# A change to a kernel

A Trainium2 kernel in raw Bass. Each change is traced through the code before it is run; then its result is given, and at the end why.

## The inputs

From the reference program:

~~~python
D_MODEL = 1024
BATCH = 1
SEQ = 1024
DEPTH = 1
DEC_BATCH = 8
DEC_SEQ = 4
PAST_LEN = 1024
PAGE_SIZE = 128
POOL_WIDTH = D_MODEL // 2
POOL_WINDOWS = (2, 4, 8, 16)
POOL_GROUP = POOL_WIDTH // len(POOL_WINDOWS)
POOL_HIST = max(POOL_WINDOWS) - 1
ATTN_WIDTH = D_MODEL - POOL_WIDTH
HEAD_DIM = 64
N_HEADS = ATTN_WIDTH // HEAD_DIM
IDX_HEADS = 4
IDX_DIM = 64
TOPK_MAX = 256
Q_BLOCK = 128
D_FF = 4 * D_MODEL
NORM_EPS = 1e-6
NEG_INF = -1e30
IN_SPLITS = (POOL_WIDTH, ATTN_WIDTH, ATTN_WIDTH, ATTN_WIDTH,
             IDX_HEADS * IDX_DIM, IDX_DIM, IDX_HEADS)
IN_WIDTH = sum(IN_SPLITS)
kernel_name = 'hymba_pool_dsa_hybrid_step'
_drawn_inputs = setup_inputs
def setup_inputs(seed: int = 0) -> dict:
    key = jax.random.key(seed)
    ks = jax.random.split(key, 20)
    n_pages = PAST_LEN // PAGE_SIZE
    n_used = DEC_BATCH * n_pages
    n_pool = (n_used * 5) // 4
    f32 = jnp.float32
    nrm = lambda k, s, sc=1.0: jax.random.normal(k, s, f32) * sc
    page_table = jax.random.permutation(ks[7], n_pool)[:n_used].reshape(DEC_BATCH, n_pages).astype(jnp.int32)
    return {
        'x_prompt': nrm(ks[0], (BATCH, SEQ, D_MODEL)),
        'x_sample': nrm(ks[1], (DEC_BATCH, DEC_SEQ, D_MODEL)),
        'cache_k': nrm(ks[2], (DEPTH, n_pool, PAGE_SIZE, N_HEADS, HEAD_DIM)),
        'cache_v': nrm(ks[3], (DEPTH, n_pool, PAGE_SIZE, N_HEADS, HEAD_DIM)),
        'cache_kidx': nrm(ks[4], (DEPTH, n_pool, PAGE_SIZE, IDX_DIM)),
        'state_pool': nrm(ks[5], (DEPTH, DEC_BATCH, POOL_HIST, POOL_WIDTH)),
        'page_table': page_table,
        'ln1': 1.0 + nrm(ks[8], (DEPTH, D_MODEL), 0.1),
        'w_in': nrm(ks[9], (DEPTH, D_MODEL, IN_WIDTH), D_MODEL ** -0.5),
        'w_pool': nrm(ks[10], (DEPTH, len(POOL_WINDOWS), POOL_GROUP, POOL_GROUP), POOL_GROUP ** -0.5),
        'pool_scale': 1.0 + nrm(ks[11], (DEPTH, POOL_WIDTH), 0.1),
        'w_out': nrm(ks[12], (DEPTH, D_MODEL, D_MODEL), D_MODEL ** -0.5),
        'ln2': 1.0 + nrm(ks[13], (DEPTH, D_MODEL), 0.1),
        'w_ff1': nrm(ks[14], (DEPTH, D_MODEL, D_FF), D_MODEL ** -0.5),
        'w_ff2': nrm(ks[15], (DEPTH, D_FF, D_MODEL), D_FF ** -0.5),
        'ln_f': 1.0 + nrm(ks[16], (D_MODEL,), 0.1),
    }
def setup_inputs(seed=0):
    import zlib
    import numpy as np
    out = dict(_drawn_inputs(seed))
    spreads = {}
    factors = {}
    for name, (base, spread) in spreads.items():
        noise = np.random.default_rng([zlib.crc32(name.encode()), seed]).standard_normal(out[name].shape)
        drawn = base * np.exp(spread * noise) if base else spread * noise
        out[name] = __import__('jax').numpy.asarray(drawn.astype(out[name].dtype))
    for name, factor in factors.items():
        out[name] = (out[name] * factor).astype(out[name].dtype)
    return out
~~~

## The kernel

This version passes the check below. Parts that the changes do not touch are left out, as marked.

~~~python
import concourse.bass as bass
from concourse import mybir
from contextlib import ExitStack
def hymba_pool_dsa_step(nc, x_prompt, x_sample, cache_k, cache_v, cache_kidx, state_pool, page_table,
                        ln1, w_in, w_pool, pool_scale, w_out, ln2, w_ff1, w_ff2, ln_f,
                        y_prompt, y_sample, k_prompt, v_prompt, kidx_prompt, pool_prompt,
                        k_sample, v_sample, kidx_sample, pool_sample):
    F = mybir.dt.float32
    R = mybir.dt.float32r
    I = mybir.dt.int32
    BF = mybir.dt.bfloat16
    U8 = mybir.dt.uint8
    ALU = mybir.AluOpType
    ACT = mybir.ActivationFunctionType
    P = 128
    NP, D = x_prompt.shape[1], x_prompt.shape[2]
    NB, TS = x_sample.shape[0], x_sample.shape[1]
    NS = NB * TS
    T = NP + NS
    KC = D // P
    H, DH = cache_k.shape[3], cache_k.shape[4]
    PAGE = cache_k.shape[2]
    NPG = page_table.shape[1]
# ... lines 24 to 27 left out
    HIST = state_pool.shape[2]
    IH = (w_in.shape[2] - PW - 3 * AW - DI) // (DI + 1)
    DFF = w_ff1.shape[2]
# ... lines 31 to 33 left out
    NT = NP // P + 1
    QB = NP // P
    TG = [(0, 384), (384, 384), (768, T - 768)]
# ... lines 37 to 39 left out
    SK = NPG * PAGE + NS
    G = 2
    BG = NB // G
# ... lines 43 to 55 left out
    N_QI, N_KI, N_U, N_V, N_K, N_Q = 0, 2, 3, 3 + C4, 3 + 2 * C4, 3 + 3 * C4
    N_OUT = 3 + 4 * C4
    N_FF = N_OUT + KC
    FG = 4
    NG = DFF // (FG * P)
    HT, ST, HK = T // 2, T // 4, KC // 2
# ... lines 62 to 67 stand in the diff
    xs_d = x_sample.rearrange("b t d -> (b t) d")
    win = w_in[0].rearrange("(k p) n -> p k n", p=P)
# ... lines 70 to 75 stand in the diff
    kp_o = k_prompt[0, 0].rearrange("(t p) h d -> p t (h d)", p=P)
# ... lines 77 to 85 left out
    with ctx:
        base = (nc.sbuf_base + 31) // 32 * 32
        def at(name, off, shape, dt):
            return nc.alloc_sbuf_tensor_at(name, shape, dt, offset=base + off, align_bytes=16)
        A_X = 0
        A_Q = A_X + 2 * KC * T * 4
        A_K = A_Q + C4 * T * 4
        A_V = A_K + C4 * T * 4
        A_M = A_V + NT * AW * 4
        A_T = A_M + (moff[QB] + T) * 4
        A_W = A_T + KC * T * 4
        A_S = A_W + 6 * KC * P * 4
        XN = KC * T * 4
# ... lines 99 to 143 left out
        UT = 16 + NS
# ... lines 145 to 162 left out
        pageT = at("pageT", A_V, [P, 2, BG, C4, PAGE], F)
        assert 2 * PB <= (NT - 1) * AW * 4
# ... lines 165 to 167 left out
        sprobT = at("sprobT", A_M + (C4 * NB * HQ + G * SK) * 4, [P, G, NPG + 1, P], F)
# ... lines 169 to 176 stand in the diff
        t_hi = {n: at(f"hi_{n}", A_V + 2 * j * TH, [P, HK, HT], R) for n, j in t_at.items()}
# ... lines 178 to 198 stand in the diff
        small = [A_S]
# ... lines 200 to 210 left out
        lnfc = sm("lnfc", [P, KC])
# ... lines 212 to 253 left out
        def take(name, b):
            plan[name] = (b, uses[b])
            uses[b] += 1
# ... lines 257 to 347 left out
        for i, g in first_tiles:
            take(("up", i, g), 3 * (i % 2) + g)
        bp, yp, xp_, dp = (6, 7), (1, 2), (4, 5), (0, 3)
        for pr in range(NPR):
            for name, pair in zip(PRODS, (bp, yp, xp_, dp, bp, dp, bp)):
# ... lines 353 to 362 stand in the diff
            take(("last", q), q % LT)
        for g in range(2):
            take(("ssqy", g), 7)
            for t in range(*TT[g]):
                for i in range(2):
                    take(("yT", t, i), 4 + (2 * t + i) % 3)
# ... lines 369 to 371 left out
        def sem(name):
            return ctx.enter_context(nc.semaphore(name))
        full = [sem(f"bank{b}_full") for b in range(8)]
        free = [sem(f"bank{b}_free") for b in range(8)]
        s_const, s_ident = sem("const_loaded"), sem("ident_made")
# ... lines 377 to 384 left out
        s_w = [sem(f"weights_loaded{s}") for s in range(2)]
        s_whi, s_wlo = sem("weights_high"), sem("weights_low")
        s_wha = sem("weights_high_by_scalar")
# ... lines 388 to 393 left out
        s_wq, s_ws = sem("head_weights"), sem("sample_weights")
# ... lines 395 to 401 stand in the diff
        s_sm = sem("sample_masked")
# ... lines 403 to 441 left out
        s_fs, s_hh, s_fl = sem("mlp_square"), sem("hidden_high"), sem("hidden_low")
        s_t12, s_tf, s_th, s_tl = sem("half_gained"), sem("half_sums"), sem("half_sums_high"), sem("half_sums_low")
        s_raw = [sem(f"pair_weights{i}") for i in range(4)]
        s_ws_, s_shi, s_slo = sem("weight_sums"), sem("sum_high"), sem("sum_low")
# ... lines 446 to 452 stand in the diff
        def wait_full(eng, name):
            b, u = plan[name]
            eng.wait_ge(full[b], u + 1)
            return bank[b]
        def wait_evac(eng, name):
            b, u = plan[name]
            eng.wait_ge(free[b], u + 1)
        def begin(pe, name):
            b, u = plan[name]
            if u:
                pe.wait_ge(free[b], u)
            return bank[b]
        def fullof(name):
            return full[plan[name][0]]
        def freeof(name):
            return free[plan[name][0]]
# ... lines 469 to 486 left out
        def _(sp):
            def x_rows(t):
                src = xp[t] if t < NT - 1 else xs_d
# ... lines 490 to 522 left out
            def unit_load(i):
                src, g, p = (ck, cv)[i // (G * NPG)], i // NPG % G, i % NPG
# ... lines 525 to 548 left out
            for i in range(2 * G * NPG):
# ... lines 550 to 559 left out
                if i == 30:
                    up_load(0, 0, N_FF, 0)
                unit_load(i)
# ... lines 563 to 569 stand in the diff
                dst = w_raw[n % 2][:, :].rearrange("p (k n) -> p k n", k=FG)
                sp.dma_start(dst, wf2[s, i]).then_inc(s_w[n % 2], 16)
            for i in range(2, FG):
                up_load(0, i, N_FF, 0)
            for pr in range(NPR):
                if pr == 0:
                    sp.wait_ge(s_wlo, N_FF + FG)
# ... lines 577 to 579 left out
                else:
                    sp.wait_ge(s_slo, 7 * (pr - 1))
                for c in range(2):
# ... lines 583 to 615 stand in the diff
                dst, src = (yp_o[t], yrow[:, t, :]) if t < NT - 1 else (ys_o, ysrow[:, :])
                sp.dma_start(dst, src).then_inc(s_yo, 16)
        @block.gpsimd
        def _(pool):
            def split(n, last_use):
                pool.wait_ge(s_w[n % 2], 16 * (n // 2 + 1))
                if last_use is not None:
                    pool.wait_ge(*last_use)
                for i in range(WQ):
                    c = slice(i * WP, i * WP + WP)
                    nc.gpsimd.tensor_tensor(w_hi[n % 2][:, c], w_raw[n % 2][:, c], zero_w[:, 0:WP], ALU.add).then_inc(s_whi, 1)
# ... lines 627 to 640 left out
            zero_w = zero[:, 0:1].broadcast_to([P, KC * P])
            WQ = 4
# ... lines 643 to 804 left out
            def ff_split(n, last_use, low_use=None):
                pool.wait_ge(s_w[n[0] % 2], n[1])
                pool.wait_ge(*last_use)
                if n[0] in act_high:
                    pool.wait_ge(s_wha, act_high.index(n[0]) + 1)
                else:
                    nc.gpsimd.tensor_tensor(w_hi[n[0] % 2][:, :], w_raw[n[0] % 2][:, :], zero_w, ALU.add).then_inc(s_whi, 1)
                    pool.wait_ge(s_whi, n[2])
                if low_use is not None:
                    pool.wait_ge(*low_use)
                nc.gpsimd.tensor_tensor(w_lo[n[0] % 2][:, :], w_raw[n[0] % 2][:, :],
                                        w_hi[n[0] % 2][:, :].bitcast(F), ALU.subtract).then_inc(s_wlo, 1)
            def block_no(n):
                return n, 16 * (n // 2 + 1), (WQ - 1) * N_FF + n + 1 - len([x for x in act_high if x < n])
            def after_tile(name):
                b, u = plan[name]
                return full[b], u + 1
# ... lines 822 to 832 left out
            for pr in range(NPR):
                a11, a12, a21, a22 = [a_part(pr, c, h) for c in range(2) for h in range(2)]
# ... lines 835 to 839 left out
                pool.wait_ge(s_slo, 7 * pr + 2)
                nc.gpsimd.tensor_tensor(a21, a22, a21, ALU.subtract).then_inc(s_ws_, 1)
                pool.wait_ge(s_ws_, 4 * pr + 2)
                nc.gpsimd.tensor_tensor(a11, a21, a11, ALU.add).then_inc(s_ws_, 1)
                sum_low(pr, 2, a21)
                pool.wait_ge(s_ws_, 4 * pr + 3)
                pool.wait_ge(s_slo, 7 * pr + 3)
                nc.gpsimd.tensor_tensor(a21, a12, a21, ALU.subtract).then_inc(s_ws_, 1)
                sum_low(pr, 3, a11)
                sum_low(pr, 4, a12)
# ... lines 850 to 875 stand in the diff
            act.dma_start(pages[0:1, :], page_table.rearrange("b p -> (b p)").rearrange("(a n) -> a n", a=1)).then_inc(s_page, 16)
            act.dma_start(g1[:, :], ln1[0].rearrange("(k p) -> p k", p=P), allow_slow_non_contiguous=True).then_inc(s_gain, 16)
# ... lines 878 to 1203 left out
            def sum_high(blk):
# ... lines 1205 to 1210 left out
                part, half, sums = ((0, 0, 0), (1, 0, 1), (1, 0, 2), (0, 0, 3), (0, 1, 0), (1, 1, 0), (1, 0, 4))[i]
                act.wait_ge(s_raw[2 * (pr % 2) + part], 16 * (pr // 2 + 1))
                if sums:
                    act.wait_ge(s_ws_, 4 * pr + sums)
                src = wr[2 * (pr % 2) + part][:, P * HK * half:P * HK * (half + 1)].rearrange("p (k n) -> p k n", k=HK)
                nc.scalar.activation(hn_hi[:, 0:HK, c], src, ACT.Copy).then_inc(s_shi, 1)
            def w_high(n, tile=None):
                act.wait_ge(s_w[n % 2], 16 * (n // 2 + 1))
                if tile is not None:
                    wait_full(act, tile)
# ... lines 1221 to 1238 stand in the diff
            w_high(N_FF + 2, ("up", 0, 2))
# ... lines 1240 to 1255 left out
            for n in range(7 * NPR):
                pr, name = n // 7, PRODS[n % 7]
                if n + 4 < 7 * NPR:
                    sum_high(n + 4)
                if name == "P1":
                    if pr:
                        act.wait_ge(s_cmb, 10 * pr - 4)
# ... lines 1263 to 1278 stand in the diff
                dst = yrow[:, t, 0:512] if t < NT - 1 else ysrow[:, 0:512]
                act.wait_ge(s_rs, 5 * (6 + t // 3 + 1))
                nc.scalar.activation(dst, ps[0:rows[t], :], ACT.Identity, scale=nrm[0:rows[t], 4, t:t + 1]).then_inc(freeof(name), 1)
            for q, (g, i, m) in enumerate(last_tiles):
                e, (t0, w) = 2 * i + m, TG[g]
# ... lines 1284 to 1304 left out
        def _(dve):
# ... lines 1306 to 1717 left out
            def combine(pr, name):
# ... lines 1719 to 1723 left out
                        nc.vector.tensor_tensor(u24[s], ps[:, 0:ST], c1[s], ALU.add).then_inc(freeof(("P6", pr, s)), 1)
# ... lines 1725 to 1727 left out
                        nc.vector.tensor_tensor(u3[s], ps[:, 0:ST], u24[s], ALU.add).then_inc(freeof(("P7", pr, s)), 1)
                if name == "P5":
                    for s in range(2):
                        wait_evac(dve, ("P7", pr, s))
                        ps = wait_full(dve, ("P5", pr, s))
                        nc.vector.tensor_tensor(u24[s], u24[s], ps[:, 0:ST], ALU.subtract).then_inc(s_cmb, 1)
                    for s in range(2):
                        dve.wait_ge(s_cmb, 10 * pr + 1 + s)
                        ps = bank[plan[("P5", pr, s)][0]]
                        nc.vector.tensor_tensor(ps[:, 0:ST], u3[s], ps[:, 0:ST], ALU.subtract).then_inc(s_cmb, 1)
                if name in ("P2", "P4", "P3"):
                    other = {"P2": c1, "P4": u3, "P3": u24}[name]
                    for s in range(2):
                        ps = wait_full(dve, (name, pr, s))
# ... lines 1742 to 1756 stand in the diff
            half_sums(1)
# ... lines 1758 to 1770 left out
            for pr in range(NPR):
# ... lines 1772 to 1786 stand in the diff
                dve.wait_ge(s_ysq, q + 1)
# ... lines 1788 to 1790 left out
                nc.vector.tensor_tensor(v, v, ysqt[:, q % 2, 0:w], ALU.add).then_inc(s_ysa, 1)
            def y_out(t):
# ... lines 1793 to 1795 left out
                nc.vector.tensor_scalar(dst, ps[0:rows[t], :], nrm[0:rows[t], 4, t:t + 1], None, ALU.mult).then_inc(freeof(name), 1)
# ... lines 1797 to 1802 left out
                nc.vector.tensor_tensor(v, ps[:, 0:w], v, ALU.add).then_inc(freeof(("last", q)), 1)
# ... lines 1804 to 1814 left out
        def _(pe):
            pe.wait_ge(s_ident, 6 + IH)
            def mm(out, lhsT, rhs, start, stop):
                return nc.tensor.matmul(out, lhsT, rhs, start=start, stop=stop)
# ... lines 1819 to 1827 left out
            def three(ps, a_hi, a_lo, b_hi, b_lo, first, end):
                mm(ps, a_hi, b_hi, first, False)
                mm(ps, a_hi, b_lo, False, False)
                return mm(ps, a_lo, b_hi, False, end)
# ... lines 1832 to 2199 left out
            def up_tile(n, i, g):
                wh = w_hi[n % 2][:, :].rearrange("p (k n) -> p k n", k=KC)
                wl = w_lo[n % 2][:, :].rearrange("p (k n) -> p k n", k=KC)
# ... lines 2203 to 2212 left out
            def product(pr, i):
                name, blk = PRODS[i], 7 * pr + i
                c = slice(HT + P * (blk % 4), HT + P * (blk % 4) + P)
                wh, wl = hn_hi[:, 0:HK, c], hn_lo[:, 0:HK, c]
                bh, bl = halves[name]
                pe.wait_ge(s_slo, blk + 1)
                for s in range(2):
                    ps = begin(pe, (name, pr, s))
                    v = slice(ST * s, ST * s + ST)
                    for k in range(HK):
# ... lines 2223 to 2259 stand in the diff
                    pe.wait_ge(s_nl, KC * (g + 1))
                up_tile(N_FF + i, i, g)
# ... lines 2262 to 2271 left out
            for pr in range(NPR):
                for i in range(7):
# ... lines 2274 to 2281 stand in the diff
                pe.wait_ge(s_ysa, (KC - 1) * (g + 1))
                for t in range(*TT[g]):
                    last = mm(ps[:, t - 3 * g:t - 3 * g + 1], ysq[:, P * t:P * t + P], ones[:, 0:1], True, True)
                last.then_inc(fullof(("ssqy", g)), 1)
            def y_T(t, i):
                ps = begin(pe, ("yT", t, i))
                pe.wait_ge(s_yg, KC * (t // 3) + 4 * i + 4)
                for k in range(4):
# ... lines 2290 to 2298 stand in the diff
                    y_sums(g - 1)
# ... lines 2300 to 2312 stand in the diff
            y_sums(2)
# ... lines 2314 to 2341 left out
~~~

## The check

Each version is built for the chip and then run in the instruction-level simulator with its race detector on. The run must end, and the outputs must be finite and agree with the reference within bounds. A version can fail by a data race, a semaphore race, a deadlock, NaN or inf, wrong values, a read of memory that it has not written, or a refusal by the build. The simulator fills memory that was never written with NaN and refuses most reads of bytes that still belong to an earlier tile.

## Change 1, to the kernel above

~~~diff
--- before.py
+++ after.py
@@ -62,6 +62,12 @@
     NPR = (DFF // P - FG) // 2
     PRODS = ["P1", "P7", "P6", "P5", "P2", "P4", "P3"]
     QUADS = {"P5": (0, 1, 1), "P2": (1, 0, 0), "P4": (2, 1, 0), "P3": (3, 0, 1)}
+    KH = 4
+    SG = (DFF // P - 2 * FG) // (2 * KH)
+    DPRODS = ["P1", "P2", "P5", "P3", "P6", "P7", "P4"]
+    NQ = 7 * SG
+    MP = KC // 2
+    NCF = 8 * MP
     in_cols = ([QI0, QI0 + P, KI0] + [U0 + P * c for c in range(C4)] + [V0 + P * c for c in range(C4)]
                + [K0 + P * c for c in range(C4)] + [Q0 + P * c for c in range(C4)])
     xp = x_prompt[0].rearrange("(t p) d -> t p d", p=P)
@@ -70,6 +76,7 @@
     wout = w_out[0].rearrange("(k p) n -> p k n", p=P)
     wf1 = w_ff1[0].rearrange("(k p) (g c n) -> g c p k n", p=P, c=FG, n=P)
     wf2 = w_ff2[0].rearrange("(g k p) (b n) -> g b p k n", k=FG, p=P, n=2 * P)
+    wf2k = w_ff2[0].rearrange("(f p) n -> p f n", p=P)
     ck = cache_k[0].rearrange("n t h d -> n t (h d)")
     cv = cache_v[0].rearrange("n t h d -> n t (h d)")
     cki = cache_kidx[0]
@@ -169,8 +176,8 @@
         assert C4 * NB * HQ + G * SK <= moff[QB] and C4 * NB * HQ + G * (SK + (NPG + 1) * P) <= moff[QB] + T
         acc = at("acc", A_Q, [P, KC, T], F)
         HS = FG * T * 4
-        hid_hi = [at(f"hid_hi{i}", A_V + 2 * i * HS, [P, FG, T], R) for i in range(2)]
-        hid_lo = [at(f"hid_lo{i}", A_V + (2 * i + 1) * HS, [P, FG, T], R) for i in range(2)]
+        hid_hi = at("hid_hi", A_V, [P, FG, T], R)
+        hid_lo = at("hid_lo", A_V + HS, [P, FG, T], R)
         stg = at("stg", A_V + 4 * HS, [P, 3, HT], F)
         TH = HK * HT * 4
         t_at = {"T2": 0, "T1": 1, "T3": 2, "T4": 3}
@@ -178,21 +185,40 @@
         t_lo = {n: at(f"lo_{n}", A_V + (2 * j + 1) * TH, [P, HK, HT], R) for n, j in t_at.items()}
         t_f = {n: at(f"f_{n}", A_V + (2 * j + 1) * TH, [P, HK, HT], F) for n, j in t_at.items()}
         hid_d = nc.dram_tensor("hidden_dram", (DFF // P, P, T), F, kind="Internal").ap()
-        hraw = [at("hraw0", A_V + 2 * HS, [P, FG, T], F), at("hraw1", A_X + XN, [P, FG, T], F),
-                at("hraw2", A_X + XN + HS, [P, FG, T], F)]
-        yrow = at("yrow", A_V, [P, NT - 1, D], F)
+        hraw = at("hraw", A_V + 2 * HS, [P, FG, T], F)
+        BQ, AQ = KH * HT * 4, KH * MP * P * 4
+        b_q = {n: at(n, A_X + j * BQ, [P, KH, HT], F) for j, n in enumerate(("b11", "b21", "b12", "b22"))}
+        a_q = {n: at(n, o, [P, KH, MP * P], F) for n, o in (("a11", A_X + 6 * BQ), ("a22", A_X + 6 * BQ + AQ),
+                                                          ("a12", A_V + 2 * HS), ("a21", A_V + 2 * HS + AQ))}
+        A_O0, A_O1 = A_V + 2 * HS + 2 * AQ, A_V + HS
+        bo_hi = [at(f"bo_hi{i}", o, [P, KH, HT], R) for i, o in enumerate((A_X + 4 * BQ, A_V))]
+        bo_lo = [at(f"bo_lo{i}", o + BQ, [P, KH, HT], R) for i, o in enumerate((A_X + 4 * BQ, A_V))]
+        ao_hi = [at(f"ao_hi{i}", o, [P, KH, MP * P], R) for i, o in enumerate((A_O0, A_O1))]
+        ao_lo = [at(f"ao_lo{i}", o + AQ, [P, KH, MP * P], R) for i, o in enumerate((A_O0, A_O1))]
+        SB = HT * 4
+        spots = [A_V + 2 * HS + 4 * AQ + i * SB for i in range(3)] + [A_W + i * SB for i in range(9)]
+        sums = {(n, i): at(f"{n}_sum{i}", spots[4 * j + i], [P, HT], F)
+                for j, n in enumerate(("P1", "P6", "P7")) for i in range(MP)}
+        assert 6 * BQ + 2 * AQ <= 2 * XN and 2 * BQ <= HS * 2 and 2 * AQ <= HS
+        assert 2 * HS + 4 * AQ + 3 * SB <= 4 * HS + 3 * HT * 4
+        hlast = at("hlast", A_X + 2 * BQ, [P, FG, T], F)
+        hl_hi = at("hl_hi", A_V, [P, FG, T], R)
+        hl_lo = at("hl_lo", A_X, [P, FG, T], R)
+        wl_raw = [at(f"wl_raw{i}", A_V + 2 * HS + i * KC * P * 4, [P, KC * P], F) for i in range(FG)]
+        yrow = at("yrow", A_V + 2 * HS, [P, NT - 1, D], F)
+        assert (NT - 1) * D * 4 <= 4 * AQ
         ysrow = at("ysrow", A_V + 4 * HS, [NS, D], F)
-        assert (NT - 1) * D * 4 <= 2 * HS and D * 4 <= 3 * HT * 4 and A_V + 4 * HS + 3 * HT * 4 <= A_W
+        assert D * 4 <= 3 * HT * 4 and A_V + 4 * HS + 3 * HT * 4 <= A_W
         WB = KC * P * 4
         w_raw = [at(f"w_raw{s}", A_W + s * WB, [P, KC * P], F) for s in range(2)]
         w_hi = [at(f"w_hi{s}", A_W + (2 + s) * WB, [P, KC * P], R) for s in range(2)]
         w_lo = [at(f"w_lo{s}", A_W + (4 + s) * WB, [P, KC * P], R) for s in range(2)]
         u_sb = [at(f"u_sb{i}", A_W + (5 - i) * WB, [P, HT], F) for i in range(2)]
         wr = w_raw + [at(f"wr{2 + s}", A_W + (2 + s) * WB, [P, KC * P], F) for s in range(2)]
-        wl_hi = [at(f"wl_hi{i}", A_X + 2 * i * WB, [P, KC * P], R) for i in range(FG)]
-        wl_lo = [at(f"wl_lo{i}", A_X + (2 * i + 1) * WB, [P, KC * P], R) for i in range(FG)]
-        ygT = at("ygT", A_X + XN, [P, KC, T], F)
-        assert 2 * FG * WB <= XN
+        wl_at = [A_X + 6 * BQ, A_X + 6 * BQ + 2 * WB, A_O1, A_O1 + 2 * WB]
+        wl_hi = [at(f"wl_hi{i}", o, [P, KC * P], R) for i, o in enumerate(wl_at)]
+        wl_lo = [at(f"wl_lo{i}", o + WB, [P, KC * P], R) for i, o in enumerate(wl_at)]
+        ygT = at("ygT", A_X + 2 * BQ, [P, KC, T], F)
         ysqt = at("ysqt", A_W + 2 * WB, [P, 2, TG[0][1]], F)
         ysq = at("ysq", A_W + 4 * WB, [P, NT * P], F)
         act_high = (N_FF + 2, N_FF + 3, N_FF + FG + 1,)
@@ -353,10 +379,13 @@
                 for s in range(2):
                     take((name, pr, s), pair[s])
             bp, yp, dp = yp, dp, bp
-        for gi in range(NG - 1):
-            for m in range(KC):
-                for g in range(3):
-                    take(("dn", gi, m, g), 3 * (m % 2) + g)
+        for m in range(KC):
+            for g in range(3):
+                take(("dn", 0, m, g), 3 * (m % 2) + g)
+        for q in range(NQ):
+            for i in range(MP):
+                for h in range(2):
+                    take(("ds", q, i, h), 2 * ((MP * q + i + 3) % 4) + h)
         LT = 4
         last_tiles = [(g, i, m) for g in range(3) for i in range(FG) for m in range(2)]
         for q in range(len(last_tiles)):
@@ -395,7 +424,7 @@
         s_relu = sem("score_relu")
         s_diag = sem("scores_causal")
         s_mask01 = sem("plain_masks")
-        s_kl = [sem(f"kidx_loaded{b}") for b in range(NB)]
+        s_kl = [sem(f"kidx_then_down_quarter_loaded{b}") for b in range(NB)]
         s_tab = sem("root_table_warm")
         s_qsw = sem("queries_swapped")
         s_zqi = sem("zqi_made")
@@ -446,7 +475,14 @@
         s_cmb = sem("products_combined")
         s_st = [sem(f"hidden_stored{i}") for i in range(3)]
         s_hd = [sem(f"hidden_loaded{i}") for i in range(4)]
-        s_lf = sem("lnf_loaded")
+        assert NB == len(a_q) + len(b_q)
+        s_qa = dict(zip(a_q, s_kl[0:4]))
+        s_qb = dict(zip(b_q, s_kl[4:8]))
+        Q_LOADED = 16 * NPG
+        s_das, s_dah, s_dal = sem("down_weight_sums"), sem("down_weight_high"), sem("down_weight_low")
+        s_dbs, s_dbh, s_dbl = sem("down_hidden_sums"), sem("down_hidden_high"), sem("down_hidden_low")
+        s_cf = sem("down_combined")
+        s_lw = sem("last_weights_loaded")
         s_ypad = sem("y_padding")
         s_ysq, s_ysa, s_yg = sem("y_squares"), sem("y_squares_added"), sem("y_gained")
         s_yo = sem("y_out")
@@ -563,7 +599,7 @@
             up_load(0, 1, N_FF, 0)
             sp.wait_ge(s_pv, G * NPG)
             sp.dma_start(w_att[:, :, :], wout[:, C4:KC, :]).then_inc(s_watt, 16)
-            sp.dma_start(lnfc[:, :], ln_f.rearrange("(k p) -> p k", p=P), allow_slow_non_contiguous=True).then_inc(s_lf, 16)
+            sp.dma_start(lnfc[:, :], ln_f.rearrange("(k p) -> p k", p=P), allow_slow_non_contiguous=True).then_inc(s_const, 16)
             def down_load(s, i, n0, back):
                 n = n0 + i
                 sp.wait_ge(s_wlo, n - 1 + 8 * back)
@@ -583,33 +619,77 @@
                     i = FG + 2 * pr + c
                     k = 2 * (pr % 2) + c
                     sp.dma_start(wr[k][:, :].rearrange("p (k n) -> p k n", k=KC), wf1[i // FG, i % FG]).then_inc(s_raw[k], 16)
-            def hidden_load(gi):
-                stores = 3 * FG + 2 * (FG * (gi - 1) + FG) if gi else 3 * FG
+            def stored_upto(n):
+                stores = 3 * FG + 2 * (n - FG)
                 for k in range(3):
                     sp.wait_ge(s_st[k], 16 * ((stores - k + 2) // 3))
-                if gi == 0:
+            def hidden_in(dst, f0, k, sem_):
+                sp.dma_start(dst[:, k:k + 2, :], hid_d[f0 + k:f0 + k + 2].rearrange("k p t -> p k t")).then_inc(sem_, 16)
+            def a_load(sg, n):
+                m, h = int(n[1]) - 1, int(n[2]) - 1
+                f0 = FG + 2 * KH * sg + KH * h
+                sp.dma_start(a_q[n][:, :, :], wf2k[:, f0:f0 + KH, MP * P * m:MP * P * (m + 1)]).then_inc(s_qa[n], 16)
+            def b_load(sg, n):
+                h, t = int(n[1]) - 1, int(n[2]) - 1
+                f0 = FG + 2 * KH * sg + KH * h
+                sp.dma_start(b_q[n][:, :, :],
+                             hid_d[f0:f0 + KH, :, HT * t:HT * (t + 1)].rearrange("k p t -> p k t")).then_inc(s_qb[n], 16)
+            sp.wait_ge(s_slo, 7 * (NPR - 1))
+            for i in range(FG):
+                down_load(0, i, N_FF + FG, 0)
+                if i == 1:
+                    stored_upto(FG)
                     for s in range(2):
                         wait_full(sp, ("P7", NPR - 1, s))
-                    dst = hraw[0]
-                else:
-                    if gi < 3:
-                        for s in range(2):
-                            wait_full(sp, ("P3", NPR - 1, s))
-                    else:
-                        sp.wait_ge(s_fl, FG * (gi - 1))
-                    dst = hraw[1 + gi % 2]
-                for h in range(2):
-                    k = slice(2 * h, 2 * h + 2)
-                    sp.dma_start(dst[:, k, :], hid_d[FG * gi + 2 * h:FG * gi + 2 * h + 2].rearrange("k p t -> p k t")).then_inc(
-                        s_hd[2 * (gi % 2) + h], 16)
-            sp.wait_ge(s_slo, 7 * (NPR - 1))
-            for gi in range(NG):
-                for i in range(FG):
-                    down_load(gi, i, N_FF + FG + FG * gi, 0)
-                    if gi == 0 and i == 1:
-                        hidden_load(0)
-                    if i == 2 and gi + 1 < NG:
-                        hidden_load(gi + 1)
+                    for k in (0, 2):
+                        hidden_in(hraw, 0, k, s_hd[k // 2])
+                    stored_upto(FG + 2 * KH)
+                    for s in range(2):
+                        wait_full(sp, ("P3", NPR - 1, s))
+                    b_load(0, "b11")
+                    a_load(0, "a11")
+            b_load(0, "b12")
+            b_load(0, "b21")
+            a_load(0, "a22")
+            sp.wait_ge(s_fl, FG)
+            a_load(0, "a12")
+            a_load(0, "a21")
+            b_load(0, "b22")
+            for sg in range(1, SG):
+                q0 = 7 * (sg - 1)
+                stored_upto(FG + 2 * KH * (sg + 1))
+                sp.wait_ge(s_dbs, 4 * (sg - 1) + 2)
+                b_load(sg, "b12")
+                sp.wait_ge(s_dal, q0 + 4)
+                a_load(sg, "a12")
+                sp.wait_ge(s_dal, q0 + 5)
+                sp.wait_ge(s_das, 4 * (sg - 1) + 4)
+                a_load(sg, "a21")
+                sp.wait_ge(s_dbl, q0 + 5)
+                sp.wait_ge(s_dbs, 4 * (sg - 1) + 4)
+                b_load(sg, "b22")
+                sp.wait_ge(s_dal, q0 + 6)
+                a_load(sg, "a11")
+                sp.wait_ge(s_dbl, q0 + 6)
+                b_load(sg, "b11")
+                sp.wait_ge(s_dbl, q0 + 7)
+                b_load(sg, "b21")
+                sp.wait_ge(s_dal, q0 + 7)
+                a_load(sg, "a22")
+            q0 = 7 * (SG - 1)
+            stored_upto(DFF // P)
+            sp.wait_ge(s_dbs, 4 * (SG - 1) + 2)
+            hidden_in(hlast, DFF // P - FG, 0, s_hd[2])
+            sp.wait_ge(s_dal, q0 + 4)
+            for i in range(2):
+                sp.dma_start(wl_raw[i][:, :].rearrange("p (k n) -> p k n", k=FG), wf2[NG - 1, i]).then_inc(s_lw, 16)
+            sp.wait_ge(s_dal, q0 + 5)
+            sp.wait_ge(s_das, 4 * (SG - 1) + 4)
+            for i in range(2, FG):
+                sp.dma_start(wl_raw[i][:, :].rearrange("p (k n) -> p k n", k=FG), wf2[NG - 1, i]).then_inc(s_lw, 16)
+            sp.wait_ge(s_dbl, q0 + 5)
+            sp.wait_ge(s_dbs, 4 * (SG - 1) + 4)
+            hidden_in(hlast, DFF // P - FG, 2, s_hd[3])
             for t in range(NT):
                 for i in range(2):
                     wait_evac(sp, ("yT", t, i))
@@ -850,26 +930,42 @@
                 sum_low(pr, 5, a22)
                 sum_low(pr, 6, a21)
             pool.wait_ge(s_slo, 7 * NPR)
-            for gi in range(NG - 1):
-                for i in range(FG):
-                    low = None
-                    if gi == 0 and i < 2:
-                        last, low = (s_slo, 7 * NPR), (s_cmb, 10 * NPR - (4 if i == 0 else 0))
-                    elif i < 2:
-                        last = after_tile(("dn", gi - 1, 2 * (i + 2) + 1, 2))
-                    else:
-                        last = after_tile(("dn", gi, 2 * (i - 2) + 1, 2))
-                    ff_split(block_no(N_FF + FG + FG * gi + i), last, low)
-            n0 = N_FF + FG + FG * (NG - 1)
-            wait_full(pool, ("dn", NG - 2, 3, 2))
             for i in range(FG):
-                n = n0 + i
-                pool.wait_ge(s_w[n % 2], 16 * (n // 2 + 1))
-                nc.gpsimd.tensor_tensor(wl_hi[i][:, :], w_raw[n % 2][:, :], zero_w, ALU.add).then_inc(s_whi, 1)
-                pool.wait_ge(s_whi, (WQ - 1) * N_FF + n + 1 - len(act_high))
-                nc.gpsimd.tensor_tensor(wl_lo[i][:, :], w_raw[n % 2][:, :], wl_hi[i][:, :].bitcast(F),
+                low = None
+                if i < 2:
+                    last, low = (s_slo, 7 * NPR), (s_cmb, 10 * NPR - (4 if i == 0 else 0))
+                else:
+                    last = after_tile(("dn", 0, 2 * (i - 2) + 1, 2))
+                ff_split(block_no(N_FF + FG + i), last, low)
+            def a_low(q, n):
+                pool.wait_ge(s_dah, q + 1)
+                nc.gpsimd.tensor_tensor(ao_lo[q % 2][:, :, :], a_q[n][:, :, :], ao_hi[q % 2][:, :, :].bitcast(F),
+                                        ALU.subtract).then_inc(s_dal, 1)
+            def a_sum(dst, x, y, op):
+                nc.gpsimd.tensor_tensor(a_q[dst][:, :, :], a_q[x][:, :, :], a_q[y][:, :, :], op).then_inc(s_das, 1)
+            for sg in range(SG):
+                q0 = 7 * sg
+                a_low(q0, "a11")
+                a_low(q0 + 1, "a12")
+                pool.wait_ge(s_qa["a21"], Q_LOADED + 16 * (sg + 1))
+                pool.wait_ge(s_qa["a22"], Q_LOADED + 16 * (sg + 1))
+                a_sum("a21", "a21", "a22", ALU.add)
+                a_low(q0 + 2, "a21")
+                pool.wait_ge(s_das, 4 * sg + 1)
+                pool.wait_ge(s_dal, q0 + 3)
+                a_sum("a21", "a21", "a11", ALU.subtract)
+                pool.wait_ge(s_das, 4 * sg + 2)
+                a_sum("a12", "a12", "a21", ALU.subtract)
+                a_low(q0 + 3, "a12")
+                a_sum("a11", "a22", "a21", ALU.subtract)
+                a_low(q0 + 4, "a21")
+                a_low(q0 + 5, "a11")
+                a_low(q0 + 6, "a22")
+            for i in range(FG):
+                pool.wait_ge(s_wha, len(act_high) + i + 1)
+                nc.gpsimd.tensor_tensor(wl_lo[i][:, :], wl_raw[i][:, :], wl_hi[i][:, :].bitcast(F),
                                         ALU.subtract).then_inc(s_wlo, 1)
-            wait_full(pool, ("dn", NG - 2, KC - 1, 2))
+            pool.wait_ge(s_cf, NCF)
             nc.gpsimd.memset(ysq[:, T:NT * P], 0.0).then_inc(s_ypad, 1)
         @block.scalar
         def _(act):
@@ -1221,18 +1317,40 @@
                 else:
                     act.wait_ge(s_slo, 7 * NPR)
                 nc.scalar.activation(w_hi[n % 2][:, :], w_raw[n % 2][:, :], ACT.Copy).then_inc(s_wha, 1)
-            def hidden_high(gi, ks=range(FG)):
-                src, slot = hraw[0 if gi == 0 else 1 + gi % 2], gi % 2
-                if gi == 0:
-                    for s in range(2):
-                        wait_full(act, ("P6", NPR - 1, s))
-                elif gi == 1:
+            def hidden_high(ks):
+                for s in range(2):
+                    wait_full(act, ("P6", NPR - 1, s))
+                for k in ks:
+                    act.wait_ge(s_hd[k // 2], 16)
+                    nc.scalar.activation(hid_hi[:, k, :], hraw[:, k, :], ACT.Copy).then_inc(s_hh, 1)
+            def product_high(q):
+                sg, name = q // 7, DPRODS[q % 7]
+                if q == 0:
                     act.wait_ge(s_fl, FG)
+                elif q == 1:
+                    wait_full(act, ("dn", 0, KC - 1, 2))
                 else:
-                    wait_full(act, ("dn", gi - 2, KC - 1, 2))
-                for k in ks:
-                    act.wait_ge(s_hd[2 * slot + k // 2], 16 * (gi // 2 + 1))
-                    nc.scalar.activation(hid_hi[slot][:, k, :], src[:, k, :], ACT.Copy).then_inc(s_hh, 1)
+                    wait_full(act, ("ds", q - 2, MP - 1, 1))
+                a, a_steps = {"P1": ("a11", 0), "P2": ("a12", 0), "P5": ("a21", 1), "P3": ("a12", 3), "P6": ("a21", 2),
+                              "P7": ("a11", 4), "P4": ("a22", 0)}[name]
+                b, b_steps = {"P1": ("b11", 0), "P2": ("b21", 0), "P5": ("b12", 1), "P3": ("b22", 0), "P6": ("b22", 2),
+                              "P7": ("b11", 3), "P4": ("b21", 4)}[name]
+                if a_steps:
+                    act.wait_ge(s_das, 4 * sg + a_steps)
+                else:
+                    act.wait_ge(s_qa[a], Q_LOADED + 16 * (sg + 1))
+                nc.scalar.activation(ao_hi[q % 2][:, :, :], a_q[a][:, :, :], ACT.Copy).then_inc(s_dah, 1)
+                if b_steps:
+                    act.wait_ge(s_dbs, 4 * sg + b_steps)
+                else:
+                    act.wait_ge(s_qb[b], Q_LOADED + 16 * (sg + 1))
+                nc.scalar.activation(bo_hi[q % 2][:, :, :], b_q[b][:, :, :], ACT.Copy).then_inc(s_dbh, 1)
+            def last_weight_high(i):
+                act.wait_ge(s_lw, 16 * FG if i >= 2 else 32)
+                act.wait_ge(s_dal, NQ)
+                if i >= 2:
+                    wait_full(act, ("ds", NQ - 2, MP - 1, 1))
+                nc.scalar.activation(wl_hi[i][:, :], wl_raw[i][:, :], ACT.Copy).then_inc(s_wha, 1)
             for k in range(HK):
                 half_gain(k)
             h_spread(2)
@@ -1263,16 +1381,25 @@
                     for s in range(2):
                         evac(("P1", pr, s), u_sb[0][:, ST * s:ST * s + ST], bank[plan[("P1", pr, s)][0]][:, 0:ST])
                 if n >= 7 * NPR - 4 and name in ("P5", "P4"):
-                    hidden_high(0, range(2) if name == "P5" else range(2, FG))
+                    hidden_high(range(2) if name == "P5" else range(2, FG))
                     if name == "P4":
                         w_high(N_FF + FG + 1)
                 if name in QUADS:
                     for s in range(2):
                         wait_evac(act, (name, pr, s))
                     store(FG + 2 * pr + QUADS[name][1], HT * QUADS[name][2], HT)
-            for gi in range(1, NG):
-                hidden_high(gi)
-            act.wait_ge(s_lf, 16)
+            for q in range(NQ):
+                product_high(q)
+            last_weight_high(0)
+            last_weight_high(1)
+            for k in range(FG):
+                wait_full(act, ("ds", NQ - 2, MP - 1, 1))
+                act.wait_ge(s_hd[2 + k // 2], 16)
+                nc.scalar.activation(hl_hi[:, k, :], hlast[:, k, :], ACT.Copy).then_inc(s_hh, 1)
+            last_weight_high(2)
+            last_weight_high(3)
+            act.wait_ge(s_const, 4 * 16)
+            act.wait_ge(s_cf, NCF)
             def y_out(t):
                 name = ("yT", t, 0)
                 ps = wait_full(act, name)
@@ -1742,15 +1869,56 @@
                         nc.vector.tensor_tensor(ps[:, 0:ST], other[s], ps[:, 0:ST], ALU.add).then_inc(s_cmb, 1)
                 if name in QUADS:
                     quad_out(pr, name, QUADS[name][2])
-            def hidden_low(gi, ks):
-                src, slot = hraw[0 if gi == 0 else 1 + gi % 2], gi % 2
-                if gi == 0:
-                    for s in range(2):
-                        wait_full(dve, ("P5", NPR - 1, s))
+            def hidden_low(ks):
+                for s in range(2):
+                    wait_full(dve, ("P5", NPR - 1, s))
                 for k in ks:
-                    dve.wait_ge(s_hh, FG * gi + k + 1)
-                    nc.vector.tensor_tensor(hid_lo[slot][:, k, :], src[:, k, :], hid_hi[slot][:, k, :].bitcast(F),
+                    dve.wait_ge(s_hh, k + 1)
+                    nc.vector.tensor_tensor(hid_lo[:, k, :], hraw[:, k, :], hid_hi[:, k, :].bitcast(F),
                                             ALU.subtract).then_inc(s_fl, 1)
+            def last_low(k):
+                dve.wait_ge(s_dbl, NQ)
+                dve.wait_ge(s_hh, FG + k + 1)
+                nc.vector.tensor_tensor(hl_lo[:, k, :], hlast[:, k, :], hl_hi[:, k, :].bitcast(F),
+                                        ALU.subtract).then_inc(s_fl, 1)
+            def product_low(q):
+                b = {"P1": "b11", "P2": "b21", "P5": "b12", "P3": "b22", "P6": "b22", "P7": "b11", "P4": "b21"}[DPRODS[q % 7]]
+                dve.wait_ge(s_dbh, q + 1)
+                nc.vector.tensor_tensor(bo_lo[q % 2][:, :, :], b_q[b][:, :, :], bo_hi[q % 2][:, :, :].bitcast(F),
+                                        ALU.subtract).then_inc(s_dbl, 1)
+            def b_sum(sg, dst, x, y, op, steps, lows):
+                if steps:
+                    dve.wait_ge(s_dbs, 4 * sg + steps)
+                dve.wait_ge(s_dbl, 7 * sg + lows)
+                nc.vector.tensor_tensor(b_q[dst][:, :, :], b_q[x][:, :, :], b_q[y][:, :, :], op).then_inc(s_dbs, 1)
+            def c_part(name, i):
+                if name in ("P1", "P6", "P7"):
+                    return sums[(name, i)][:, :]
+                m, t = {"P2": (i, 0), "P3": (i, 1), "P4": (i + MP, 0), "P5": (i + MP, 1)}[name]
+                return acc[:, m, HT * t:HT * (t + 1)]
+            combined = [0]
+            def combine_parts(dst, x, y, op, i, needs=0):
+                if needs:
+                    dve.wait_ge(s_cf, needs)
+                nc.vector.tensor_tensor(c_part(dst, i), c_part(x, i), c_part(y, i), op).then_inc(s_cf, 1)
+                combined[0] += 1
+            def product_add(q, i):
+                sg, name = q // 7, DPRODS[q % 7]
+                v = c_part(name, i)
+                for h in range(2):
+                    c = slice(ST * h, ST * h + ST)
+                    ps = wait_full(dve, ("ds", q, i, h))
+                    done = freeof(("ds", q, i, h))
+                    if sg == 0 and name in ("P1", "P6", "P7"):
+                        nc.vector.tensor_copy(v[:, c], ps[:, 0:ST]).then_inc(done, 1)
+                    elif sg == 0 and name == "P5":
+                        nc.vector.tensor_tensor(v[:, c], ps[:, 0:ST], v[:, c], ALU.subtract).then_inc(done, 1)
+                    else:
+                        nc.vector.tensor_tensor(v[:, c], ps[:, 0:ST], v[:, c], ALU.add).then_inc(done, 1)
+            def product_settled(q):
+                for i in range(MP):
+                    for h in range(2):
+                        wait_evac(dve, ("ds", q, i, h))
             half_sums(0)
             for q in range(3):
                 first_out(q)
@@ -1772,15 +1940,68 @@
                 for name in PRODS[2:]:
                     combine(pr, name)
                     if pr == NPR - 1 and name in ("P4", "P3"):
-                        hidden_low(0, range(1) if name == "P4" else range(1, FG))
-            for gi in range(NG - 1):
-                for m in range(KC):
-                    if m in (3, 5):
-                        hidden_low(gi + 1, range(m - 3, m - 1))
-                    for g, (t0, w) in enumerate(TG):
-                        ps = wait_full(dve, ("dn", gi, m, g))
-                        v = acc[:, m, t0:t0 + w]
-                        nc.vector.tensor_tensor(v, ps[:, 0:w], v, ALU.add).then_inc(freeof(("dn", gi, m, g)), 1)
+                        hidden_low(range(1) if name == "P4" else range(1, FG))
+            for m in range(KC):
+                if m == 5:
+                    product_low(0)
+                for g in range(3):
+                    ps = wait_full(dve, ("dn", 0, m, g))
+                    v = acc[:, m, TG[g][0]:TG[g][0] + TG[g][1]]
+                    nc.vector.tensor_tensor(v, ps[:, 0:TG[g][1]], v, ALU.add).then_inc(freeof(("dn", 0, m, g)), 1)
+            for m in range(KC):
+                for g in range(3):
+                    wait_evac(dve, ("dn", 0, m, g))
+            for i in range(MP):
+                combine_parts("P3", "P3", "P5", ALU.subtract, i)
+            for k in range(3):
+                dve.wait_ge(s_st[k], 16 * ((3 * FG + 4 * 2 * NPR - k + 2) // 3))
+            for q in range(NQ):
+                sg, name, tail = q // 7, DPRODS[q % 7], q // 7 == SG - 1
+                if q == 0:
+                    dve.wait_ge(s_cf, MP)
+                for i in range(MP):
+                    if tail and name == "P4":
+                        combine_parts("P7", "P7", "P6", ALU.add, i)
+                        combine_parts("P4", "P4", "P7", ALU.add, i, combined[0])
+                        dve.wait_ge(s_cf, combined[0])
+                    product_add(q, i)
+                    if tail and name == "P4":
+                        last_low(i)
+                    if i == 1:
+                        if name == "P1":
+                            product_low(q + 1)
+                            for n in ("b11", "b12"):
+                                dve.wait_ge(s_qb[n], Q_LOADED + 16 * (sg + 1))
+                            b_sum(sg, "b12", "b11", "b12", ALU.subtract, 0, 1)
+                        elif name == "P5":
+                            product_low(q + 1)
+                            b_sum(sg, "b22", "b22", "b12", ALU.add, 1, 4)
+                        elif name == "P3":
+                            b_sum(sg, "b11", "b22", "b11", ALU.subtract, 2, 1)
+                            product_low(q + 1)
+                        elif name == "P6":
+                            b_sum(sg, "b21", "b21", "b22", ALU.subtract, 3, 2)
+                            product_low(q + 1)
+                        elif q + 1 < NQ:
+                            product_low(q + 1)
+                if tail and name in ("P2", "P5", "P6", "P7"):
+                    product_settled(q)
+                if tail and name == "P2":
+                    for i in range(MP):
+                        combine_parts("P2", "P2", "P1", ALU.add, i)
+                if tail and name == "P5":
+                    for i in range(MP):
+                        combine_parts("P3", "P3", "P5", ALU.subtract, i)
+                if tail and name == "P6":
+                    for i in range(MP):
+                        combine_parts("P6", "P6", "P1", ALU.add, i)
+                    for i in range(MP):
+                        combine_parts("P3", "P3", "P6", ALU.add, i, combined[0] - MP + 1)
+            for i in range(MP):
+                combine_parts("P5", "P7", "P5", ALU.subtract, i)
+            assert combined[0] == NCF
+            dve.wait_ge(s_cf, NCF)
+            product_settled(NQ - 1)
             def y_add(q):
                 g, e = q // KC, q % KC
                 t0, w = TG[g]
@@ -2223,37 +2444,46 @@
                         last = three(ps[:, 0:ST], wh[:, k, :], wl[:, k, :], bh[:, k, v], bl[:, k, v],
                                      k == 0, k == HK - 1)
                     last.then_inc(fullof((name, pr, s)), 1)
-            def down(gi):
-                slot = gi % 2
-                if gi:
-                    pe.wait_ge(s_fl, FG * (gi + 1))
+            def down():
                 for i in range(FG):
-                    n = N_FF + FG + FG * gi + i
+                    n = N_FF + FG + i
                     pe.wait_ge(s_wlo, n + 1)
                     wh = w_hi[n % 2][:, :].rearrange("p (k n) -> p k n", k=FG)
                     wl = w_lo[n % 2][:, :].rearrange("p (k n) -> p k n", k=FG)
-                    if gi == 0 and i == 0:
+                    if i == 0:
                         for g, (t0, w) in enumerate(TG):
                             ps = begin(pe, ("dn", 0, 0, g))
                             for k in range(FG):
                                 pe.wait_ge(s_hh, k + 1)
-                                mm(ps[:, 0:w], wh[:, k, 0:P], hid_hi[slot][:, k, t0:t0 + w], k == 0, False)
-                                mm(ps[:, 0:w], wl[:, k, 0:P], hid_hi[slot][:, k, t0:t0 + w], False, False)
+                                mm(ps[:, 0:w], wh[:, k, 0:P], hid_hi[:, k, t0:t0 + w], k == 0, False)
+                                mm(ps[:, 0:w], wl[:, k, 0:P], hid_hi[:, k, t0:t0 + w], False, False)
                         for k in range(FG):
                             pe.wait_ge(s_fl, k + 1)
                             for g, (t0, w) in enumerate(TG):
                                 ps = bank[plan[("dn", 0, 0, g)][0]]
-                                last = mm(ps[:, 0:w], wh[:, k, 0:P], hid_lo[slot][:, k, t0:t0 + w], False, k == FG - 1)
+                                last = mm(ps[:, 0:w], wh[:, k, 0:P], hid_lo[:, k, t0:t0 + w], False, k == FG - 1)
                                 if k == FG - 1:
                                     last.then_inc(fullof(("dn", 0, 0, g)), 1)
-                    for m in range(1 if gi == 0 and i == 0 else 0, 2):
+                    for m in range(1 if i == 0 else 0, 2):
                         for g, (t0, w) in enumerate(TG):
-                            ps = begin(pe, ("dn", gi, 2 * i + m, g))
+                            ps = begin(pe, ("dn", 0, 2 * i + m, g))
                             for k in range(FG):
                                 last = three(ps[:, 0:w], wh[:, k, P * m:P * m + P], wl[:, k, P * m:P * m + P],
-                                             hid_hi[slot][:, k, t0:t0 + w], hid_lo[slot][:, k, t0:t0 + w],
+                                             hid_hi[:, k, t0:t0 + w], hid_lo[:, k, t0:t0 + w],
                                              k == 0, k == FG - 1)
-                            last.then_inc(fullof(("dn", gi, 2 * i + m, g)), 1)
+                            last.then_inc(fullof(("dn", 0, 2 * i + m, g)), 1)
+            def down_product(q):
+                pe.wait_ge(s_dbl, q + 1)
+                pe.wait_ge(s_dal, q + 1)
+                for i in range(MP):
+                    c = slice(P * i, P * i + P)
+                    for h in range(2):
+                        v = slice(ST * h, ST * h + ST)
+                        ps = begin(pe, ("ds", q, i, h))
+                        for k in range(KH):
+                            last = three(ps[:, 0:ST], ao_hi[q % 2][:, k, c], ao_lo[q % 2][:, k, c],
+                                         bo_hi[q % 2][:, k, v], bo_lo[q % 2][:, k, v], k == 0, k == KH - 1)
+                        last.then_inc(fullof(("ds", q, i, h)), 1)
             for i, g in first_tiles:
                 pe.wait_ge(s_wlo, N_FF + i + 1)
                 if i == 0:
@@ -2274,8 +2504,9 @@
                     if pr == 0 and i == 1:
                         pe.wait_ge(s_tl, 4 * HK)
                     product(pr, i)
-            for gi in range(NG - 1):
-                down(gi)
+            down()
+            for q in range(NQ):
+                down_product(q)
             def y_sums(g):
                 ps = begin(pe, ("ssqy", g))
                 pe.wait_ge(s_ypad, 1)
@@ -2290,9 +2521,7 @@
                     last = nc.tensor.transpose(ps[0:rows[t], P * k:P * k + P], ygT[:, 4 * i + k, P * t:P * t + rows[t]],
                                                ident[:, :])
                 last.then_inc(fullof(("yT", t, i)), 1)
-            n0 = N_FF + FG + FG * (NG - 1)
-            slot = (NG - 1) % 2
-            pe.wait_ge(s_fl, FG * NG)
+            pe.wait_ge(s_fl, 2 * FG)
             for q, (g, i, m) in enumerate(last_tiles):
                 e, (t0, w) = 2 * i + m, TG[g]
                 if g and e == 3:
@@ -2300,13 +2529,13 @@
                 if g and e >= 5:
                     y_T(3 * (g - 1) + e - 5, 0)
                     y_T(3 * (g - 1) + e - 5, 1)
-                pe.wait_ge(s_wlo, n0 + i + 1)
+                pe.wait_ge(s_wlo, N_FF + 2 * FG + i + 1)
                 ps = begin(pe, ("last", q))
                 wh = wl_hi[i][:, :].rearrange("p (k n) -> p k n", k=FG)
                 wl = wl_lo[i][:, :].rearrange("p (k n) -> p k n", k=FG)
                 for k in range(FG):
                     last = three(ps[:, 0:w], wh[:, k, P * m:P * m + P], wl[:, k, P * m:P * m + P],
-                                 hid_hi[slot][:, k, t0:t0 + w], hid_lo[slot][:, k, t0:t0 + w], k == 0, k == FG - 1)
+                                 hl_hi[:, k, t0:t0 + w], hl_lo[:, k, t0:t0 + w], k == 0, k == FG - 1)
                 last.then_inc(fullof(("last", q)), 1)
             for t in range(*TT[2]):
                 y_T(t, 0)
~~~

### Trace

1. Hunks in order.
   - Constants: KH, SG, DPRODS, NQ, MP, NCF; the view `wf2k`.
   - SBUF layout: single `hid_hi/hid_lo/hraw`; quarters `a_q`, `b_q`; operands `ao_*`, `bo_*`; `sums` in `spots`; `hlast`, `hl_*`, `wl_raw`; moved `yrow`, `wl_*`, `ygT`.
   - PSUM plan: `dn` for group 0 only, then `ds` tiles on all 8 banks.
   - Semaphores: s_kl reused as `s_qa/s_qb` with base `Q_LOADED`; new s_da*, s_db*, s_cf, s_lw; s_lf folded into s_const.
   - SP: `stored_upto`, quarter loads, last loads.
   - Pool: `a_low`, `a_sum`, `wl_lo`.
   - ScalarE: `product_high`, `last_weight_high`, `hl_hi`.
   - VectorE: `product_low`, `b_sum`, `product_add`, `combine_parts`, `last_low`, a new wait on s_st.
   - TensorE: `down()` without groups, `down_product`, last tiles on `hl_*`.

2. Numbers. T = 1024 + 32 = 1056, HT = 528, ST = 264, KC = 8, DFF//P = 32, FG = 4, NG = 8. `NPR = (DFF // P - FG) // 2` = 14. SG = (32 - 8)//8 = 3, NQ = 21, MP = 4, NCF = 32. Blocks: 0..3 by `down()`, 4..27 by three groups of eight, 28..31 by the last tiles. All 32 are covered once.

3. Is the seven-product algebra right? Pool makes a21 = a21+a22, then minus a11; a12 = a12 - a21; a11 = a22 - a21 (which is the old a11 - a21). VectorE makes b12 = b11 - b12, b22 = b22 + b12, b11 = b22 - b11 (old b22 - b12), b21 = b21 - b22. These are the Winograd operands with P5 and P4 negated. The quarters should be C11 = P1+P2, C12 = P1+P6+P3-P5, C21 = P1+P6+P7+P4, C22 = P1+P6+P7-P5.
   With residuals X: first P3 = X12 - X22. In group 0, P5 = P5 - X22. At the tail P3 - P5 gives X12 - P5 plus the P3 sums. P6 += P1, P3 += P6, P7 += P6, P4 += P7, and finally P5 = P7 - P5 restores X22. Every sign agrees.

4. Does the s_cf count reach NCF? Initial 4, P2 tail 4, P5 tail 4, P6 tail 8, P4 tail 8, final 4: 32. It matches the assert.

5. PSUM. Bank 2*((4q+i+3)%4)+h: i=0 uses 6 and 7, i=1 uses 0 and 1, i=3 uses 4 and 5. Each q takes every bank once, 264 fp32 per bank, and `begin` waits for the previous evacuation. Settling one q therefore also covers the earlier uses of those banks, such as P1 under P2.

6. Space. HS = 16896, AQ = 8192, BQ = 8448, XN = 33792. `6*BQ + 2*AQ` = 67072 against 2*XN = 67584. `2*HS + 4*AQ + 3*SB` = 33792 + 32768 + 6336 = 72896 against 73920. `yrow` is 32768, equal to 4*AQ. All the asserts hold.

7. `spots`: the first three start at A_V + 66560 and run to 72896, while `stg` starts at A_V + 67584. The P1 sums therefore overwrite staging rows that hidden-store DMAs read. Some wait on s_st is needed before group 0 writes P1, and VectorE has one:
   `dve.wait_ge(s_st[k], 16 * ((3 * FG + 4 * 2 * NPR - k + 2) // 3))`.
   Is its count reachable?
   For k=0: (12 + 112 + 2)//3 = 42, so 672. For k=1: 125//3 = 41, so 656. For k=2: 124//3 = 41, so 656.

8. How many stores exist? The printed ScalarE loop runs, once per product in QUADS,
   `store(FG + 2 * pr + QUADS[name][1], HT * QUADS[name][2], HT)`;
   the inner `for s` holds only `wait_evac`, so there is one store per quad. QUADS has four names, so each pair makes 4, and 14 pairs make 56. With the 3*FG = 12 first stores the total is 68. This agrees with `stored_upto(DFF // P)`: 12 + 2*28 = 68, and with the replaced `hidden_load` for gi = 7: 12 + 2*(24 + 4) = 68. The final values on s_st are then 16*(70//3) = 368, 16*(69//3) = 368 and 16*(68//3) = 352.
   The body of `store` is left out. If it raised the semaphore twice per call, SP's waits, which the passing version also used, would count half the stores. Their arithmetic fits one increment of 16 per store in rotation over three slots. The wait asks for 124 stores where 68 exist: `4 * 2 * NPR` counts eight per pair.

9. Can anything raise s_st further? No printed line after the pairs stores to `hid_d`. VectorE therefore stops at this wait after the four initial `combine_parts`, before q = 0. Following the others: `product_low(0)` was issued at m == 5, so TensorE can run `down_product(0)` once s_dal reaches 1. Then q = 1 waits `s_dbl` ≥ 2, whose `product_low(1)` stands behind the blocked wait. TensorE stops. ScalarE at q = 2 needs `("ds", 0, MP-1, 1)`, which fills, and then b12 at s_dbs ≥ 1, a VectorE increment. It stops. SP waits `s_dbs` ≥ 2, and Pool waits s_dah. Nothing releases the chain.

10. Remaining places. At the P5 tail, P3 = P3 - P5 is followed by `product_add` of P3, which rereads that part with no wait on s_cf; TensorE's fill depends on P5's evacuations, `s_dbl` and `s_dal`, none of which needs the combine. The Trainium skill says the VectorE drain does not make a same-engine read-after-write safe, though one intervening instruction was measured to be enough. It is a possible race, but lies far behind the stopped wait. Quarter loads: b12 of group 1 waits for b22's sum at `s_dbs` ≥ 2, the last reader of b12, so it is ordered. `a21` waits s_dal q0+5 and s_das 4, which cover its readers.

11. Is anything met before the hang? `hidden_high` and `hidden_low` write the single `hid_*` in the place of the old slot 0. `bo_hi[1]` at A_V waits for `("dn", 0, 7, 2)`, the last reader of the hidden rows there, and `ao_hi[0]` waits s_fl ≥ 4 for `hraw`. These are ordered.

12. Weighing. The unreachable VectorE wait on s_st (672 against 368) is certain on every schedule and met before the first product is added. The missing s_cf wait at the P5 tail is only possible, and later. The forecast is a hang.

Verdict before the run: it deadlocks (chance of passing: 5 in 100).

### Result

The version deadlocked.

~~~text
DeadlockException: Deadlock detected!
simulate(): machine quiescent with 13 timeline(s) still parked — deadlock:
  Core 0: DVE is stuck at I-8322 (EventSemaphore, just before kernel.py:1913): hidden_stored0 (Sem235) is 368 and must be >= 672. Everything found on this core that adds to it has run; ACT I-5300 (DMACopy, kernel.py:1289) is the last in program order.
  Core 0: PL is stuck at I-2996 (TensorTensor, kernel.py:942): down_weight_high (Sem243) is 3 and must be >= 4. ACT I-5323 (Activation, kernel.py:1342) would add 1, but comes 2 instructions after I-5320, where ACT is stuck; 17 more instructions would add to it.
  Core 0: SP is stuck at I-1787 (DMACopy, kernel.py:635): do
~~~

## Trying a fix

Steps 7 to 9 found this fault: DVE demands 672 on `hidden_stored0`, which ends at 368, because `4 * 2 * NPR` counts eight stores a pair instead of four. With `4 * NPR` the thresholds become 368, 368 and 352. Two missing orderings behind the hang, at `s_cf` and `s_lw`, are mended too.

~~~diff
--- before.py
+++ after.py
@@ -1347,5 +1347,5 @@
                 nc.scalar.activation(bo_hi[q % 2][:, :, :], b_q[b][:, :, :], ACT.Copy).then_inc(s_dbh, 1)
             def last_weight_high(i):
-                act.wait_ge(s_lw, 16 * FG if i >= 2 else 32)
+                act.wait_ge(s_lw, 16 * FG)
                 act.wait_ge(s_dal, NQ)
                 if i >= 2:
@@ -1955,9 +1955,9 @@
                 combine_parts("P3", "P3", "P5", ALU.subtract, i)
             for k in range(3):
-                dve.wait_ge(s_st[k], 16 * ((3 * FG + 4 * 2 * NPR - k + 2) // 3))
+                dve.wait_ge(s_st[k], 16 * ((3 * FG + 4 * NPR - k + 2) // 3))
             for q in range(NQ):
                 sg, name, tail = q // 7, DPRODS[q % 7], q // 7 == SG - 1
-                if q == 0:
-                    dve.wait_ge(s_cf, MP)
+                if q == 0 or tail and name == "P3":
+                    dve.wait_ge(s_cf, combined[0])
                 for i in range(MP):
                     if tail and name == "P4":
~~~

The corrected count covers all 68 stores before the P1 sums reuse staging bytes, so DVE can proceed. At the tail, P3 now waits for the combines that wrote its parts. ScalarE waits for all four last weight loads, since the later two could otherwise mix into a count of 32; their issue needs nothing after that wait. No space changes. The risk is another fault in the long product chain or a left-out count of `s_const`. Chance of passing: 77 in 100.

The patched version passed the check.

The run confirms that the chain now ends with right values; the patched version was not run on a chip. `4 * NPR` cures the hang and gives up no part of the change. The other two waits were not tested alone, so the runs do not show whether the check would fail without either. `16 * FG` on `s_lw` gives up the overlap of the first two conversions with the later two loads; a second semaphore for those loads would keep it.

## Why change 1 failed

The deciding rule is from the code: a `wait_ge` above the sum of all increments never ends. Before the change VectorE needed no such wait: no product sums lay on the `stg` rows, and SP's `hidden_load` asked for 68 stores by a count that could be reached. The repaired wait still holds the P1 sums off those rows until their stores have landed. A chip would hang as well: the Trainium skill's page on debugging hangs lists unsatisfiable semaphore waits as a cause.

The trace in hindsight. The forecast was right, by the reported cause. Steps 7 and 8 decided it, and their counts hold on a recount. Step 9's chain agrees with the message for VectorE and for Pool's wait on `s_dah`.

Step 8 inferred the increment of the left-out body of `store`; the printed 368 settles it at 16 per store. Step 6's bound against A_W rests on the left-out `moff`. The possible read-after-write on P3 at the P5 tail (step 10) was not run; the patched version does not have it, since `if q == 0 or tail and name == "P3":` now waits for `combined[0]`.

Step 10 overlooked a second possible race, also not reached: `last_weight_high` waited for 32 on `s_lw`, which four loads raise. The later two are ordered neither after that wait nor after the first two's increments, so part of their increments could fill the count before the first two had landed. The patched version waits for `16 * FG`.

To carry over. When a change adds a wait on a semaphore's count, add up the increments by running the loops that make them, here the store calls. Compare the target with the total that can arrive before the wait must end, and with the other waits on that semaphore, here `stored_upto`.
